# A change to a kernel

A Trainium2 kernel in raw Bass. Each change is traced through the code before it is run; then its result is given, and at the end why.

## The inputs

From the reference program:

~~~python
D_MODEL = 1024
BATCH = 1
SEQ = 256
DEPTH = 2
N_A_LAYERS = DEPTH // 2
N_B_LAYERS = DEPTH - N_A_LAYERS
QB = 128
DA_HEAD_DIM = 64
DA_HEADS = D_MODEL // (2 * DA_HEAD_DIM)
DA_QK = DA_HEADS * 2 * DA_HEAD_DIM
DA_V = DA_HEADS * 2 * DA_HEAD_DIM
DA_IN = 2 * DA_QK + DA_V + DA_V
LAMBDA_INIT = tuple(0.8 - 0.6 * math.exp(-0.3 * l) for l in range(N_A_LAYERS))
SB_HEAD_DIM = 64
SB_HEADS = D_MODEL // SB_HEAD_DIM
SB_W = SB_HEADS * SB_HEAD_DIM
SB_IN = SB_W + SB_W
ROPE_THETA = 500000.0
ROT_DIM = DA_HEAD_DIM // 4
RMS_EPS = 1e-6
N_AB_LAYERS = (DEPTH + 1) // 2
N_C_LAYERS = DEPTH // 2
M_HEADS = 4
M_QK_DIM = 64
M_V_DIM = 128
M_CHUNK = 64
GATE_SOFTCAP = 15.0
G_HEADS = 4
G_K_DIM = 128
G_V_DIM = 128
G_CHUNK = 64
SHORT_CONV = 4
C_HEADS = 8
C_K_DIM = D_MODEL // C_HEADS
C_V_DIM = D_MODEL // C_HEADS
C_CHUNK = 32
D_FF = 2816
FFN_CONV = 3
EPS = 1e-6
M_QK = M_HEADS * M_QK_DIM
M_V = M_HEADS * M_V_DIM
G_QK = G_HEADS * G_K_DIM
G_V = G_HEADS * G_V_DIM
def setup_inputs(seed=0):
    out = dict(first_inputs(seed))
    for name, value in second_inputs(seed + 1).items():
        if name != "x":
            out[name + "_2"] = value
    return out
def setup_inputs(seed=0):
    import zlib
    import numpy as np
    out = dict(_drawn_inputs(seed))
    spreads = {}
    factors = {'a_q_norm': 3.567,
     'a_k_norm': 3.083,
     'a_lk2': 8.0,
     'a_subln': 2.781,
     'kv_norm': 4.094,
     'b_norm': 3.904,
     'norm_gains_2': 3.275,
     'ab_m_norm_2': 8.0,
     'ab_g_a_log_2': 8.0,
     'ab_g_dt_bias_2': 3.098,
     'ab_g_norm_2': 8.0,
     'c_lb_logits_2': 8.0,
     'c_norm_2': 8.0,
     'ffn_conv_b_2': 8.0}
    for name, (base, spread) in spreads.items():
        noise = np.random.default_rng([zlib.crc32(name.encode()), seed]).standard_normal(out[name].shape)
        drawn = base * np.exp(spread * noise) if base else spread * noise
        out[name] = __import__('jax').numpy.asarray(drawn.astype(out[name].dtype))
    for name, factor in factors.items():
        out[name] = (out[name] * factor).astype(out[name].dtype)
    return out
~~~

## The kernel

This version passes the check below. Parts that the changes do not touch are left out, as marked.

~~~python
import itertools
import math
import numpy as np
import concourse.bass as bass
from concourse import mybir
F32 = mybir.dt.float32
F32R = mybir.dt.float32r
I32 = mybir.dt.int32
ALU = mybir.AluOpType
ACT = mybir.ActivationFunctionType
AX = mybir.AxisListType
P = 128
D = 1024
S = 256
ST = S // P
KT = D // P
NC = 512
# ... lines 18 to 36 left out
    at = 0
# ... lines 38 to 49 left out
def _const():
    at = 0
    for name, n in [("causal_neg", P), ("cos", ST * ROT // 2), ("sin", ST * ROT // 2), ("upper", P),
                    ("after", P), ("sb_neg", P), ("neg_ones", P), ("ones", P), ("sb_bias", P), ("stack", 16),
                    ("levels", HB * (len(LEVELS) - 1)), ("ident64", HB), ("select", 4 * P), ("near", 16 * FAR), ("near_ident", NEAR)]:
        CONST[name] = (at, n)
        at += n
    return at
N_CONST = _const()
FIRST_CONST = CONST["upper"][0]
N_FIRST = P + KT
def constant_table():
    t = np.zeros((P, N_CONST), np.float32)
    r, c = np.arange(P)[:, None], np.arange(P)[None, :]
    def put(name, value):
        at, n = CONST[name]
        t[:, at:at + n] = value
    put("upper", r <= c)
    put("after", r > c)
    put("sb_neg", -(r >= c).astype(np.float32))
    put("neg_ones", -1.0)
    put("ones", 1.0)
    put("causal_neg", np.where(c <= r, 0.0, NEG))
    put("sb_bias", np.where(r < c, 0.0, NEG))
    put("stack", r % 16 == np.arange(16)[None, :])
    rb, cb = r % HB, np.arange(HB)[None, :]
    put("levels", np.concatenate([(rb // (2 * n) == cb // (2 * n)) & (rb // n % 2 == 0) & (cb // n % 2 == 1)
                                  for n in LEVELS[:-1]], 1))
    put("ident64", rb == cb)
    half = ROT // 2
    inv = np.power(np.float32(ROPE_THETA), -np.arange(half, dtype=np.float32) / np.float32(half))
    ang = np.arange(S, dtype=np.float32)[:, None] * inv.astype(np.float32)[None, :]
    for name, f in (("cos", np.cos), ("sin", np.sin)):
# ... lines 83 to 89 stand in the diff
    put("near_ident", near == np.arange(NEAR)[None, :])
    return t
PAR = {}
def _par():
    at = 0
    for name, n in [("qk_gain", 2 * DA_DIM), ("lam_in", 4 * DA_DIM), ("gate_bias", 16), ("a_log", 4), ("qk_col", 2)]:
        PAR[name] = (at, n)
        at += n
    return at
N_PAR = _par()
FFN_LAG = 4
HIDDEN = FFN_LAG + 2
def small_parameters(a):
    cols, par = np.zeros((P, 6 * P), np.float32), np.zeros((P, N_PAR), np.float32)
    def put(name, value):
        v = value.reshape(-1, P)
        cols[:, ROW[name]:ROW[name] + v.shape[0]] = v.T
    put("a_norm", a["a_norm"][0])
    put("kv_norm", a["kv_norm"])
    put("b_norm", a["b_norm"][0])
    put("subln", a["a_subln"][0])
    for l in range(2):
        put(f"n{l}0", a["norm_gains_2"][l, 0])
        put(f"n{l}2", a["norm_gains_2"][l, 2])
    put("m_norm", a["ab_m_norm_2"][0])
    put("g_norm", a["ab_g_norm_2"][0])
    put("c_norm", a["c_norm_2"][0])
    put("lb", a["c_lb_logits_2"])
    put("conv_m", a["ab_conv_m_2"][0])
# ... lines 119 to 188 left out
        self.queue, self.done, self.value = queue, nc.alloc_semaphore(f"{name}_done"), {}
# ... lines 190 to 192 left out
    def mark(self, *step):
        self.count += 1
        if step:
            self.value[step] = self.count
        return 1
    def also(self, *step):
        self.value[step] = self.count
    def wait_ge(self, other, *step):
        value = other.value.get(step, 1)
        if self.met.get(other.done.name, 0) < value:
            self.met[other.done.name] = value
            self.q.wait_ge(other.done, value)
def build(nc, a, out):
# ... lines 206 to 238 left out
    psum = nc.alloc_psum_tensor("psum", [P, 8, NC], F32)
    def c_(name, lo=0, hi=None):
        at, n = CONST[name]
        return const[:, at + lo:at + (n if hi is None else hi)]
# ... lines 243 to 266 left out
    def blk(j):
        return slice((j % 2) * P, (j % 2 + 1) * P)
    ident = first[:, 0:P]
# ... lines 270 to 286 left out
    def dve_lo():
# ... lines 288 to 292 left out
        dve.q.tensor_tensor(w_lo[i % SPLIT][:, :], raw[i % RAW][:, :], w_hi[i % SPLIT][:, :].bitcast(F32),
                            ALU.subtract).then_inc(dve.done, dve.mark("lo", i))
# ... lines 295 to 299 left out
    def mm(o, lhs, rhs, start=True, stop=True, loose=False):
        kw = {"skip_group_check": True} if loose else {}
        return pe.q.matmul(o, lhs, rhs, start=start, stop=stop, **kw)
# ... lines 303 to 307 left out
    def tr(o, src, n=P):
        return pe.q.transpose(o, src, ident[0:n, 0:n])
    def pe_idle(n):
        for _ in range(n):
            mm(psum[:, 0, 0:P], ident, ident)
# ... lines 313 to 318 left out
    def pe_quarter(name, c, i, kind, src_t, u, pair, free=(), free1=(), first=False, between=None):
# ... lines 320 to 327 left out
        for b in range(2):
# ... lines 329 to 333 left out
            for kk in range(PK):
                k = i * PK + kk
                if kind == "tokens":
                    last = mm3(psum[:, banks[b], :], [v[:, k, b * P:(b + 1) * P] for v in src_t],
                               (hi[:, kk, :], lo[:, kk, :]), k == 0, k == KT - 1)
                else:
                    if first:
                        pe.wait_ge(dve, u, "lo", i, kk)
                    for f in (2 * b, 2 * b + 1):
                        fs = slice(f * P, (f + 1) * P)
# ... lines 344 to 354 left out
    def token_products(n, i, t, src_t, bank):
        hi, lo = (view(w[n % SPLIT], 0, PK, NC) for w in (w_hi, w_lo))
        for kk in range(PK):
            k = i * PK + kk
            last = mm3(psum[:, bank, :], [v[:, k, t * P:(t + 1) * P] for v in src_t], (hi[:, kk, :], lo[:, kk, :]),
# ... lines 360 to 371 left out
    def act_token_half(name, c, dst, pair, norm=None):
# ... lines 373 to 377 left out
        act.q.activation(dst[:, 0], psum[:, 2 * pair, :], ACT.Copy, scale=scale).then_inc(
            act.done, act.mark("ev", name, c))
    def dve_token_half(name, c, dst, pair, norm=None):
        dve.wait_ge(pe, "half1", name, c)
        if norm:
            dve.wait_ge(act, "rstd", norm, 1)
            dve.q.tensor_scalar(dst[:, 1], psum[:, 2 * pair + 1, :], norm_rstd[norm][1], None, ALU.mult).then_inc(
                dve.done, dve.mark("ev", name, c))
        else:
            dve.q.tensor_copy(dst[:, 1], psum[:, 2 * pair + 1, :]).then_inc(dve.done, dve.mark("ev", name, c))
    def act_feature_half(name, c, dst, pair, scale=1.0):
        act.wait_ge(pe, "half0", name, c)
        act.q.activation(dst[:, 0:2, :], psum[:, 2 * pair, :].rearrange("p (f t) -> p f t", f=2), ACT.Copy,
                         scale=scale).then_inc(act.done, act.mark("ev", name, c))
    def dve_feature_half(name, c, dst, pair, scale=1.0):
        dve.wait_ge(pe, "half1", name, c)
        dve.q.tensor_scalar(dst[:, 2:4, :], psum[:, 2 * pair + 1, :].rearrange("p (f t) -> p f t", f=2), scale, None,
# ... lines 395 to 398 left out
    def act_rstd(sums, n, dst, *step, eps=eps1):
        act.wait_ge(pool, "eps")
        act.q.activation(dst, sums, ACT.Ln, scale=1.0 / n, bias=eps).then_inc(act.done, act.mark("ln", *step))
        act.wait_ge(act, "ln", *step)
        act.q.activation(dst, dst, ACT.Exp, scale=-0.5).then_inc(act.done, act.mark("rstd", *step))
# ... lines 404 to 406 left out
        sums, rstd = norm_sums[name], norm_rstd[name]
# ... lines 408 to 419 left out
    def dve_rms_diag(name):
        for t in range(ST):
            dve.wait_ge(act, "rstd", name, t)
            last = dve.q.tensor_scalar(rms_diag[:, t, :], ident, norm_rstd[name][t], None, ALU.mult)
        last.then_inc(dve.done, dve.mark("rms_diag", name))
    def pe_rms_row(name, bank, *free):
# ... lines 426 to 428 left out
        for t in range(ST):
            last = mm(psum[:, bank, t * P:(t + 1) * P], c_("ones"), rms_diag[:, t, :])
        last.then_inc(pe.done, pe.mark("rms_row", name))
    def dve_rms_row(name, bank):
        dve.wait_ge(pe, "rms_row", name)
        dve.q.tensor_copy(rms_row, psum[:, bank, 0:S]).then_inc(dve.done, dve.mark("rms_row", name))
    def dve_feature_rms(name, c, dst, pair, scale, norm):
        dve.wait_ge(dve, "rms_row", norm)
        for b in range(2):
            dve.wait_ge(pe, f"half{b}", name, c)
            dve.q.scalar_tensor_tensor(dst[:, 2 * b:2 * b + 2, :],
                                       psum[:, 2 * pair + b, :].rearrange("p (f t) -> p f t", f=2), scale,
                                       rms_row.unsqueeze(1).broadcast_to([P, 2, S]), ALU.mult, ALU.mult).then_inc(
                dve.done, dve.mark(EV[b], name, c))
    def pe_feature(name, src, kk, ready, bank=None):
        b = 4 + kk if bank is None else bank
        for step in ready:
            pe.wait_ge(*step)
        for j in range(2):
            for t in range(ST):
                last = tr(psum[:, b, (j * ST + t) * P:(j * ST + t + 1) * P],
# ... lines 450 to 453 left out
    def act_first_features(name, dst, gain):
        act.wait_ge(pe, "turned", name, 0)
        for k in range(2):
            act.q.activation(dst[0][:, k, :], x_turned(k), ACT.Copy, scale=gain(k)).then_inc(
                act.done, act.mark("hi", name, 0, k))
    def dve_first_features(name, dst, gain):
        for k in range(2):
            dve.wait_ge(act, "hi", name, 0, k)
            dve.q.scalar_tensor_tensor(dst[1][:, k, :], x_turned(k), gain(k), dst[0][:, k, :].bitcast(F32), ALU.mult,
                                       ALU.subtract).then_inc(dve.done, dve.mark(name, "lo", 0, k))
        dve.also(name, "lo", 0)
    def act_feature(name, kk, dsts, turned=None, bank=None):
        b = 4 + kk if bank is None else bank
# ... lines 467 to 472 left out
    def dve_feature(name, kk, dsts, bank=None):
        b = 4 + kk if bank is None else bank
        dve.wait_ge(act, "hi", name, kk)
        for (hi, lo), gain in dsts:
            for j in range(2):
                k, x = 2 * kk + j, psum[:, b, j * S:(j + 1) * S]
                if gain:
                    last = dve.q.scalar_tensor_tensor(lo[:, k, :], x, gain(k), hi[:, k, :].bitcast(F32), ALU.mult,
                                                      ALU.subtract)
                else:
                    last = dve.q.tensor_tensor(lo[:, k, :], x, hi[:, k, :].bitcast(F32), ALU.subtract)
# ... lines 484 to 505 left out
    def dve_head_norm(name, dst, o, gates, heads, sq, ready):
        sums, rstd = head_sums[name], head_rstd[name]
        for step in ready:
            dve.wait_ge(*step)
        for t in range(ST):
            dve.q.tensor_tensor(dst[:, t], o[:, t], gates[:, t], ALU.mult).then_inc(dve.done, dve.mark("gated", name, t))
        for t in range(ST):
            dve.wait_ge(act, "square", name, t)
            dve.q.tensor_reduce(sums[:, t, :], sq[:, t], AX.X, ALU.add).then_inc(dve.done, dve.mark("sums", name, t))
        dve.wait_ge(act, "rstd", name)
        for t in range(ST):
            dve.wait_ge(dve, "gated", name, t)
            dve.q.tensor_tensor(dst[:, t], dst[:, t], rstd[:, t, :].unsqueeze(2).broadcast_to([P, heads, P]),
                                ALU.mult).then_inc(dve.done, dve.mark("heads", name, t))
    def dve_add(name, c):
        for t in range(ST):
            dst = x_res[:, t, c * NC:(c + 1) * NC]
            dve.wait_ge(pe, f"half{t}", name, c)
            dve.q.tensor_tensor(dst, psum[:, 2 * c + t, :], dst, ALU.add).then_inc(
# ... lines 525 to 528 left out
    def pool_post_gain(layer, which, *ready):
        for step in ready:
            pool.wait_ge(*step)
        gain = a["norm_gains_2"][layer, which, :].rearrange("(a n) -> a n", a=1).broadcast_to([P, D])
# ... lines 533 to 566 left out
    def act_first_hi(half):
        act.q.wait_ge(arrived[0] if half else in_half, 16)
        cs = slice(half * NC, (half + 1) * NC)
        act.q.activation(w_hi[0][:, cs], raw[0][:, cs], ACT.Copy).then_inc(act.done, act.mark("first_hi", half))
        if half:
            act.also("hi", 0)
    def dve_first_lo(half):
        dve.wait_ge(act, "first_hi", half)
        cs = slice(half * NC, (half + 1) * NC)
        dve.q.tensor_tensor(w_lo[0][:, cs], raw[0][:, cs], w_hi[0][:, cs].bitcast(F32), ALU.subtract).then_inc(
# ... lines 577 to 620 left out
    def sp_x(kk):
        cs = slice(kk * S, (kk + 1) * S)
        sp.q.dma_start(x_res[:, :, cs], a["x"][0].rearrange("(t p) d -> p t d", p=P)[:, :, cs]).then_inc(in_x[kk], 16)
# ... lines 624 to 672 left out
    tile_cols = [slice(0, P), slice(P, 3 * P)]
# ... lines 674 to 679 left out
        at = 4 * A_COLS[c]
# ... lines 681 to 686 left out
    def pe_a_quarter(n):
        c = 3 + n // 4
        pe_quarter("A", c, n % 4, "tokens", u_t, "na", 0, *by_bank(a_evicted(c - 1)))
# ... lines 690 to 711 left out
    def pe_a_turn(c):
# ... lines 713 to 719 left out
        for t in range(ST):
            for j in range(4):
                last = tr(psum[:, b + t, j * P:(j + 1) * P], a_chunk(c)[:, t, j * P:(j + 1) * P])
# ... lines 723 to 747 left out
    def dve_a_rope(c):
        x = a_groups(c)
        if c % 2:
            dve.wait_ge(act, "rstd", "A.qk", c)
            dve.q.tensor_tensor(x, x, qk_rstd[:, c].unsqueeze(3).broadcast_to([P, ST, 8, DA_DIM]), ALU.mult).then_inc(
# ... lines 753 to 756 left out
        for i, part in enumerate((t1, t2, t1, t2)):
            last = dve.q.tensor_tensor(parts[:, i], part, turns[:, c % 2, i].unsqueeze(2).broadcast_to([P, ST, 8, 8]),
# ... lines 759 to 761 left out
        dve.q.tensor_tensor(t1, parts[:, 0], parts[:, 1], ALU.subtract)
        dve.q.tensor_tensor(t2, parts[:, 2], parts[:, 3], ALU.add).then_inc(dve.done, dve.mark("A.rope", c))
    def pe_a_scores(h):
# ... lines 765 to 771 left out
        rows = [slice(64 * c, 64 * c + 64) for c in range(2)]
        for c, r in enumerate(rows):
            mm(sc[:, c, 0:P], qt[r, h, 0:P], kt[r, h, 0:P], True, False, True)
        for c, r in enumerate(rows):
# ... lines 776 to 779 left out
    def pe_a_mixed(h):
# ... lines 781 to 788 left out
        for j in range(3):
            last = tr(bt[:, j * P:(j + 1) * P], mixed[h % 2][:, j * P:(j + 1) * P])
        last.then_inc(pe.done, pe.mark("A.mix_turned", h))
    def pe_a_values(h):
        z, vh = h % 2, slice(h * P, (h + 1) * P)
# ... lines 794 to 847 left out
    def dve_a_out(h):
        dve.wait_ge(pe, "A.value", h)
        dve.q.tensor_tensor(ao_tok[:, :, h * P:(h + 1) * P], bo[:, 0:S].rearrange("p (t n) -> p t n", t=ST),
                            inv[:, h, :, 0].unsqueeze(2).broadcast_to([P, ST, P]), ALU.mult).then_inc(
            dve.done, dve.mark("A.out", h))
    def pair_cols(e):
        return slice(e * S, (e + 1) * S)
# ... lines 855 to 872 left out
    def dve_a_pair_norm(e):
# ... lines 874 to 876 left out
        dve.q.tensor_tensor(y, y, ao_rstd[:, e].unsqueeze(3).broadcast_to([P, ST, 2, P]), ALU.mult).then_inc(
# ... lines 878 to 884 left out
    def pe_a_out(n):
        c, i = A_FIRST[n]
        free = [[(act, "A.mixT", DA_HEADS - 1), (dve, "A.out", DA_HEADS - 1)]] if c else by_bank(a_evicted(7))
        pe_quarter("Ao", c, i, "tokens", u2_t, "ya", c, *free)
    def pe_a():
        pe_a_first()
        for i in range(1, 4):
            pe_quarter("A", 0, i, "tokens", u_t, "na", 0, A_BEFORE[0], between=pe_a_turns if i == 1 else None)
        pe_chunk("A", 1, "tokens", u_t, "na", a_pair(1), A_BEFORE[1])
        for i in range(4):
            pe_quarter("A", 2, i, "tokens", u_t, "na", 0, *by_bank(A_BEFORE[2]))
# ... lines 896 to 929 left out
    def act_a():
# ... lines 931 to 937 left out
        act.q.activation(ident_r[:, :], ident, ACT.Copy)
        act.q.activation(causal_r[:, 0:P], c_("causal_neg"), ACT.Copy)
        act.q.activation(causal_r[:, P:2 * P], ident, ACT.Copy, scale=0.0)
        act.q.activation(causal_r[:, 2 * P:], c_("causal_neg"), ACT.Copy).then_inc(act.done, act.mark("A.causal"))
# ... lines 942 to 1009 left out
    def dve_a_lambda():
        dve.wait_ge(act, "A.lam_e")
        dve.q.tensor_tensor(neg_lam, lam_e[:, 1:2], lam_e[:, 0:1], ALU.subtract).then_inc(
            dve.done, dve.mark("A.neg_lam"))
        dve.wait_ge(dve, "A.neg_lam")
        dve.q.tensor_scalar(neg_lam, neg_lam, LAMBDA_INIT, None, ALU.subtract).then_inc(dve.done, dve.mark("A.lam"))
    def dve_a_parameters():
        dve.q.wait_ge(in_gain, 32)
        for at in (0, 64):
            last = dve.q.memset(qk_col[at:at + ROT, :], 1.0)
        last.then_inc(dve.done, dve.mark("A.qk_col"))
        for i, (name, half) in enumerate((("cos", 0), ("sin", 1), ("sin", 0), ("cos", 1))):
            last = dve.q.tensor_tensor(
                turns[:, :, i], c_(name).rearrange("p (t d) -> p t d", t=ST).unsqueeze(1).broadcast_to([P, 2, ST, 8]),
                qk_gain[:, :, 8 * half:8 * half + 8].unsqueeze(2).broadcast_to([P, 2, ST, 8]), ALU.mult)
# ... lines 1025 to 1136 left out
    def pe_b_quarter(n):
        if n < 16:
            c = 4 + n // 4
            pe_quarter("B", c, n % 4, "tokens" if c < 6 else "features", u_t if c < 6 else u2_t, "nb" if c < 6 else "nb2", 0,
# ... lines 1141 to 1156 left out
    def pe_b_scores(hp):
# ... lines 1158 to 1161 left out
        rows = [slice(64 * c, 64 * c + 64) for c in range(2)]
        for c, r in enumerate(rows):
            mm(zz[:, c, 0:S], kt[r, hp, 0:P], qt[r, hp, :], True, False, True)
        for c, r in enumerate(rows):
            mm(zz[:, c, S:384], kt[r, hp, P:S], qt[r, hp, P:S], False, False, True)
        for c in range(2):
            last = mm(zz[:, c, :].rearrange("p (j n) -> p j n", n=P)[:, 0:3:2, :], ident_r[:, :],
                      sb_bias_r[:, :].unsqueeze(1).broadcast_to([P, 2, P]), False, True, True)
# ... lines 1170 to 1179 left out
    def pe_b_value(hp):
        i, bank = hp % 2, 2 + hp % 2
# ... lines 1182 to 1186 left out
        heads = [(c, slice(64 * c, 64 * c + 64), slice((2 * hp + c) * 64, (2 * hp + c) * 64 + 64)) for c in range(2)]
        for c, r, vh in heads:
            mm(psum[r, bank, 0:S], bv_tok[:, 0, vh], stick[i][:, c, 0:S], True, False, True)
        for c, r, vh in heads:
            last = mm(psum[r, bank, P:S], bv_tok[:, 1, vh], stick[i][:, c, S:384], False, True, True)
        last.then_inc(pe.done, pe.mark("B.value", hp))
    YB_PART = (0, 0, 1, 2)
    def yb_tiles(kk):
        return slice(2 * kk, 2 * kk + 2)
# ... lines 1196 to 1200 left out
    def dve_yb(kk):
        dve.wait_ge(act, "hi", "yb", kk)
        dve.q.tensor_tensor(u2_t[1][:, yb_tiles(kk), :], by_t[:, yb_tiles(kk), :],
                            u2_t[0][:, yb_tiles(kk), :].bitcast(F32), ALU.subtract).then_inc(
# ... lines 1205 to 1215 left out
    def act_b_neg():
        act.q.wait_ge(in_const, 16)
        act.q.activation(sb_neg_r[:, :], c_("sb_neg"), ACT.Copy)
        act.q.activation(neg_ones_r[:, :], c_("neg_ones"), ACT.Copy)
        act.q.activation(sb_bias_r[:, :], c_("sb_bias"), ACT.Copy).then_inc(act.done, act.mark("B.neg"))
# ... lines 1221 to 1245 left out
    def dve_b_soft(hp):
# ... lines 1247 to 1252 left out
        dve.q.tensor_tensor(soft_lo[i][:, :, :], soft[i], soft_hi[i][:, :, :].bitcast(F32), ALU.subtract).then_inc(
            dve.done, dve.mark("B.soft", hp))
    B_PARTS = (slice(0, 4), slice(4, 6), slice(6, 8))
    def dve_b_gated(part):
        tiles = B_PARTS[part]
# ... lines 1258 to 1270 left out
    def dve_lower_bounds():
# ... lines 1272 to 1274 left out
        dve.q.tensor_tensor(lbe, lg, lbm.unsqueeze(1).broadcast_to([P, 2, 8]), ALU.subtract).then_inc(
# ... lines 1276 to 1281 left out
        dve.q.tensor_tensor(lbe, lbe, lbs.unsqueeze(1).broadcast_to([P, 2, 8]), ALU.mult).then_inc(
# ... lines 1283 to 1286 left out
        dve.q.tensor_tensor(lb, lb, lbe[:, 0, :], ALU.subtract).then_inc(dve.done, dve.mark("C.lb5"))
# ... lines 1288 to 1293 left out
    def pe_b():
# ... lines 1295 to 1323 left out
        for n, (c, i) in enumerate(A_OUT):
            pe_quarter("Bo", c, i, "tokens", u2_t, "yb", c,
# ... lines 1326 to 1435 left out
    c_row, b_row = view(big, 5128, S), view(big, 5384, S)
# ... lines 1437 to 1441 left out
    gu, gu_f = view(scr, 0, 4, ST, P), view(scr, 0, 2, NC)
    kd, state = view(scr, 0, 4, P), view(scr, 512, 4, P)
    dg = view(scr, 1024, 8, P)
    attn = view(scr, 2048, 8, P)
    at_ = view(scr, 3072, 8, P)
    at_near, at_far = view(scr, 4096, 8, HB), view(scr, 4608, 8, HB)
    cm = [view(scr, 5120 + i * 512, 8, HB) for i in range(2)]
    v_new, rhs = view(scr, 4096, ST, 4, P), view(scr, 5120, ST, 4, P)
    xb = view(scr, 6144, 2, 2, 4, HB)
    o_raw = view(scr, 6144, ST, 4, P)
    xt = view(scr, 7168, 8, P)
    yy = view(scr, 8192, 8, HB)
    g_sq = view(scr, 8192, ST, 4, P)
    gq, gk, gv = cv[:, 4:8, :], cv[:, 8:12, :], cv[:, 12:16, :]
    g_tok, th = tiny(ST, 16), tiny(ST, 8)
    f_soft, a_pos, a_s, a_s2, a_log1, beta, gate, u_tok, a_tok, enm = [tiny(ST, 4) for _ in range(10)]
    ln_rk, rk, b_rk, eps_q = [tiny(ST, 4) for _ in range(4)]
    ea, eg, b_eg = tiny(4), tiny(4), tiny(4)
    den, nd = tiny(ST, 4), tiny(ST, 4)
    half_rstd = tiny(ST)
    id4 = ident.unsqueeze(1).broadcast_to([P, 4, P])
    LAST = len(LEVELS) - 1
    K_, Q_, V_, M_ = range(4)
    AB_PAIR = (0, 1, 0, 1, 0, 1, 1)
    def quad(buf, q):
        return buf[:, 4 * q:4 * q + 4, :]
    def b4(b):
        return psum[:, b, :].rearrange("p (j n) -> p j n", n=P)
# ... lines 1470 to 1476 stand in the diff
        return v.unsqueeze(2).broadcast_to([P, 4, P])
    def ab_evicted(c):
        return [(dve, "ev", "AB", c)] if c < 4 else [(act, "ev", "AB", c)] if c > 4 else evicted("AB", c)
    AB_FREE = {0: [[(dve, "Bo", "x0", 0)], [(dve, "Bo", "x0", 1)]], 1: [[(dve, "Bo", "x", 0)], [(dve, "Bo", "x", 1)]]}
    def pe_ab_quarter(c, i):
        free = AB_FREE.get(c) or by_bank(ab_evicted(5 if c == 6 else c - 2))
        pe_quarter("AB", c, i, "features" if c < 4 else "tokens", u_t, "n00", AB_PAIR[c], *free)
    def act_gate_w():
        act.q.wait_ge(in_gate_w, 16)
        act.wait_ge(dve, "B.gated", 2)
        act.q.activation(gate_both[:, :, 0, :], gate_w[:, :, :], ACT.Copy).then_inc(act.done, act.mark("AB.gate_w"))
    def dve_gate_w():
        dve.wait_ge(act, "AB.gate_w")
        dve.q.tensor_tensor(gate_both[:, :, 1, :], gate_w[:, :, :], gate_both[:, :, 0, :].bitcast(F32), ALU.subtract).then_inc(
            dve.done, dve.mark("AB.gate_w"))
    def pe_gate_rows():
        pe.wait_ge(dve, "AB.gate_w")
        for k in range(KT):
            if k % 2 == 0:
                pe.wait_ge(dve, "n00", "lo", k // 2)
            both = gate_both[:, k, :, :].rearrange("p a n -> p (a n)")
            mm(psum[0:32, 4, 0:S], both, u_t[0][:, k, :], k == 0, False, True)
            last = mm(psum[0:32, 4, 0:S], both, u_t[1][:, k, :], False, k == KT - 1, True)
        last.then_inc(pe.done, pe.mark("AB.gate_rows"))
    def dve_gate_rows():
        dve.wait_ge(pe, "AB.gate_rows")
        dve.q.tensor_copy(g_row[0:32, :], psum[0:32, 4, 0:S]).then_inc(dve.done, dve.mark("AB.g_row"))
    def pe_gate_tokens():
        pe.wait_ge(dve, "AB.g_row")
        for t in range(ST):
            last = mm(psum[:, 5, t * 16:(t + 1) * 16], g_row[0:32, t * P:(t + 1) * P], c_("stack")[0:32, :])
# ... lines 1508 to 1531 left out
    def dve_gates():
# ... lines 1533 to 1546 left out
        for term in (15, 13, 11, 9, 7, 5, 3):
            dve.wait_ge(dve, "AB.series", term + 2)
            dve.q.scalar_tensor_tensor(a_log1, a_log1, 1.0 / term, a_s2, ALU.add, ALU.mult).then_inc(
                dve.done, dve.mark("AB.series", term))
        dve.wait_ge(dve, "AB.series", 3)
        dve.q.scalar_tensor_tensor(a_log1, a_log1, 1.0, a_s, ALU.add, ALU.mult).then_inc(
            dve.done, dve.mark("AB.series", 1))
        dve.wait_ge(dve, "AB.series", 1)
        dve.q.tensor_scalar(a_log1, a_log1, 2.0, None, ALU.mult).then_inc(dve.done, dve.mark("AB.log1"))
        dve.wait_ge(dve, "AB.log1")
        dve.q.scalar_tensor_tensor(a_log1, g_tok[:, :, 8:12], 0.0, a_log1, ALU.max, ALU.add).then_inc(
            dve.done, dve.mark("AB.softplus"))
        dve.wait_ge(dve, "AB.softplus")
        dve.wait_ge(act, "AB.ea")
        dve.q.scalar_tensor_tensor(gate, a_log1, -1.0, ea.unsqueeze(1).broadcast_to([P, ST, 4]), ALU.mult,
                                   ALU.mult).then_inc(dve.done, dve.mark("AB.gate"))
    def pe_u():
        pe.wait_ge(act, "AB.f_ln")
        pe.wait_ge(dve, "AB.g_row")
        mm(psum[:, 4, 0:4], c_("upper"), f_soft[:, 0, :])
        mm(psum[:, 4, 4:8], c_("ones"), f_soft[:, 0, :], True, False)
        mm(psum[:, 4, 4:8], c_("upper"), f_soft[:, 1, :], False, True).then_inc(pe.done, pe.mark("AB.u"))
    def dve_u():
        dve.wait_ge(pe, "AB.u")
        dve.q.tensor_copy(u_tok, tok_heads(psum[:, 4, 0:8])).then_inc(dve.done, dve.mark("AB.u"))
        dve.wait_ge(dve, "AB.u")
        dve.wait_ge(act, "AB.tanh")
        dve.q.scalar_tensor_tensor(a_tok, th[:, :, 0:4], 15.0, u_tok, ALU.mult, ALU.add).then_inc(
            dve.done, dve.mark("AB.a_tok"))
# ... lines 1576 to 1595 stand in the diff
    CONV = {K_: (8, "conv_g", 12, 4), Q_: (4, "conv_g", 12, 0), V_: (12, "conv_g", 12, 8), M_: (0, "conv_m", 4, 0)}
    def dve_ab_evict(c):
        if c >= 2:
            dve.wait_ge(act, "tap3", c - 2, 3)
            dve.wait_ge(dve, "conv", c - 2)
        dve_feature_rms("AB", c, raw_cv[c % 2], AB_PAIR[c], 1.0, "n00")
    def act_tap3(c):
        tiles, taps, stride, base = CONV[c]
        act.wait_ge(dve, "ev", "AB", c)
        for f in range(4):
            act.q.activation(cv[:, tiles + f, :], raw_cv[c % 2][:, f, :], ACT.Copy,
                             scale=col(taps, 3 * stride + base + f)).then_inc(act.done, act.mark("tap3", c, f))
    def dve_taps_of(c, fs):
        tiles, taps, stride, base = CONV[c]
        for tap in (2, 1, 0):
            back = 3 - tap
            for f in fs:
                if tap == 2:
                    dve.wait_ge(act, "tap3", c, f)
                else:
                    dve.wait_ge(dve, "tap", c, tap + 1, f)
                dst = cv[:, tiles + f, :]
                dve.q.scalar_tensor_tensor(dst[:, back:], raw_cv[c % 2][:, f, 0:S - back],
                                           col(taps, tap * stride + base + f), dst[:, back:], ALU.mult,
                                           ALU.add).then_inc(dve.done, dve.mark("tap", c, tap, f))
        dve.also("conv", c)
    def act_v_product(n):
        tiles, taps, stride, base = CONV[V_]
        if n < 2:
# ... lines 1625 to 1632 left out
    def pool_v_add(n):
# ... lines 1634 to 1637 left out
        dst = gv[:, :, n + 1:]
        pool.q.tensor_tensor(dst, dst, taps_out[n % 2][:, :, 0:S - n - 1], ALU.add).then_inc(
# ... lines 1640 to 1643 left out
        tiles = CONV[c][0]
# ... lines 1645 to 1652 left out
    def pe_ss(c, bank, free):
        pe.wait_ge(act, "AB.sq", c)
        pe.wait_ge(*free)
        for t in range(ST):
            for h in range(4):
                last = mm(psum[:, bank, 8 + t * 4 + h:9 + t * 4 + h], sq_qk[c][:, h, t * P:(t + 1) * P], c_("ones", 0, 1))
        last.then_inc(pe.done, pe.mark("AB.ss", c))
    def pe_gsum():
        pe.wait_ge(pool, "AB.gu")
        pe.wait_ge(dve, "rms_row", "n00")
        for i in range(2):
            last = mm(psum[:, 6 + i, :], c_("after"), gu_f[:, i, :])
        last.then_inc(pe.done, pe.mark("AB.gsum"))
    def pe_eg():
        pe.wait_ge(dve, "AB.gate")
        mm(psum[:, 5, 0:4], c_("upper"), gate[:, 1, :]).then_inc(pe.done, pe.mark("AB.eg"))
    def act_eg():
        act.wait_ge(pe, "AB.eg")
        act.q.activation(eg, psum[:, 5, 0:4], ACT.Exp).then_inc(act.done, act.mark("AB.eg"))
    def act_rk():
        act.wait_ge(pe, "AB.ss", K_)
        act.wait_ge(pool, "eps")
        act.q.activation(ln_rk, tok_heads(psum[:, 5, 8:16]), ACT.Ln, bias=eps1).then_inc(act.done, act.mark("AB.ln_ss"))
        act.wait_ge(act, "AB.ln_ss")
        act.q.activation(ln_rk, ln_rk, ACT.Copy, scale=-0.5).then_inc(act.done, act.mark("AB.ln_rk"))
        act.wait_ge(act, "AB.ln_rk")
        act.q.activation(rk, ln_rk, ACT.Exp).then_inc(act.done, act.mark("AB.rk"))
    def act_dg():
        act.wait_ge(pe, "AB.gsum")
        act.wait_ge(act, "AB.ln_rk")
        for h in range(4):
            for t in range(ST):
                last = act.q.activation(dg[:, 2 * h + t, :], psum[:, 6 + h // 2, (h % 2) * S + t * P:][:, 0:P], ACT.Exp,
                                        bias=ln_rk[:, t, h:h + 1])
            if h % 2:
                last.then_inc(act.done, act.mark("AB.dg", h // 2))
    def dve_b_rk():
        dve.wait_ge(act, "AB.rk")
        dve.wait_ge(dve, "AB.beta")
        dve.q.tensor_tensor(b_rk, beta, rk, ALU.mult).then_inc(dve.done, dve.mark("AB.b_rk"))
        dve.wait_ge(act, "AB.eg")
        dve.wait_ge(dve, "AB.b_rk")
        dve.q.tensor_tensor(b_eg, b_rk[:, 1, :], eg, ALU.mult).then_inc(dve.done, dve.mark("AB.b_eg"))
    def pe_b_rows():
# ... lines 1697 to 1714 stand in the diff
        pe.wait_ge(act, "AB.eg")
        pe.wait_ge(dve, "AB.b_row")
        for j in range(8):
            last = mm(psum[:, 4 + j // 4, (j % 4) * P:(j % 4 + 1) * P], gk[:, j // 2, blk(j)], gk[:, j // 2, blk(j)])
            if j % 4 == 3:
                last.then_inc(pe.done, pe.mark("AB.kk", j // 4))
# ... lines 1721 to 1727 stand in the diff
            dve.wait_ge(dve, "AB.at0", q)
            for dst, g, cols in ((at_near, 0, 0), (at_near, 1, 1), (at_far, 0, 1)):
                r, cols = halves[g], halves[cols]
                last = dve.q.tensor_tensor(quad(dst, q)[halves[side(q, g)]], quad(at_, q)[r, :, cols],
                                           b4(4 + q)[r, :, cols], ALU.mult)
            last.then_inc(dve.done, dve.mark("AB.at", q))
    def pe_kq():
        pe.wait_ge(act, "cv", Q_)
        for q in range(2):
            pe.wait_ge(dve, "AB.at0", q)
            for j in range(4 * q, 4 * q + 4):
                last = mm(psum[:, 6 + q, (j % 4) * P:(j % 4 + 1) * P], gk[:, j // 2, blk(j)], gq[:, j // 2, blk(j)])
            last.then_inc(pe.done, pe.mark("AB.kq", q))
    def pe_k_t():
        pe.wait_ge(dve, "AB.at", 1)
        for h in range(4):
            last = tr(psum[:, 5, h * P:(h + 1) * P], gk[:, h, 0:P])
        last.then_inc(pe.done, pe.mark("AB.k_t"))
    def dve_attn():
        for q in range(2):
            dve.wait_ge(pe, "AB.kq", q)
            dve.q.tensor_tensor(quad(attn, q), quad(dg, q), b4(6 + q), ALU.mult).then_inc(
                dve.done, dve.mark("AB.attn", q))
    def dve_kd():
        dve.wait_ge(pe, "AB.k_t")
        for h in range(4):
            last = dve.q.tensor_scalar(kd[:, h, :], psum[:, 5, h * P:(h + 1) * P], dg[:, 2 * h, P - 1:P], None, ALU.mult)
        last.then_inc(dve.done, dve.mark("AB.kd"))
    def dve_eps_q():
        dve.wait_ge(pe, "AB.ss", Q_)
        dve.q.tensor_scalar(eps_q, tok_heads(psum[:, 4, 8:16]), EPS, P * EPS, ALU.add, ALU.mult).then_inc(
            dve.done, dve.mark("AB.eps_q"))
    halves = (slice(0, HB), slice(HB, P))
# ... lines 1761 to 1768 left out
    def pe_cm_t():
        pe.wait_ge(pool, "AB.cm", 0)
        for q in range(2):
            pe.wait_ge(dve, *(("AB.kd",) if q else ("AB.eps_q",)))
            for j in range(4):
                for g in halves:
                    last = mm(h4(4 + q)[g, j, :], cm[0][g, 4 * q + j, :], ident[g, g])
            last.then_inc(pe.done, pe.mark("AB.cm_t", q))
    def dve_level0():
        id64 = c_("ident64").unsqueeze(1).broadcast_to([P, 4, HB])
# ... lines 1779 to 1806 left out
    def act_yy(i):
        g = slice(0, P) if i < LAST else halves[1]
# ... lines 1809 to 1835 left out
    def dve_xx(i):
        for q in range(2):
            dve.wait_ge(pe, "AB.xy", i, q)
            dst = xb[:, q].rearrange("p x j n -> p (x j n)")
            change = psum[:, 5:7, :].rearrange("p b n -> p (b n)")[:, S:S + NC] if q else psum[:, 7, :]
            dve.q.tensor_tensor(dst, dst, change, ALU.subtract).then_inc(dve.done, dve.mark("AB.xx", i, q))
    def act_xt():
        for q in range(2):
            act.wait_ge(dve, "AB.xx", LAST - 1, q)
        for g in halves:
            last = act.q.activation(xt.rearrange("p (q j) n -> p q j n", q=2)[g, :, :, g], xb[g, :, 1], ACT.Copy)
        last.then_inc(act.done, act.mark("AB.xt"))
    def dve_xt():
        for q in range(2):
            dve.wait_ge(pe, "AB.xy", LAST, q)
            dve.q.tensor_scalar(quad(xt, q)[0:HB, :, HB:P], h4(4 + q)[0:HB], -1.0, None, ALU.mult).then_inc(
                dve.done, dve.mark("AB.xt", q))
    def pool_xt():
        pool.wait_ge(pool, "AB.cm", 5)
        pool.q.memset(xt[HB:P, :, 0:HB], 0.0).then_inc(pool.done, pool.mark("AB.xt0"))
    def pool_cm(i):
        if i == 0:
            for q in range(2):
                pool.wait_ge(dve, "AB.at", q)
        elif i == 2:
            pool.wait_ge(dve, "AB.xx", 0, 1)
            pool.wait_ge(pe, "AB.cm_t", 1)
        elif i > 2:
            pool.wait_ge(pe, "AB.cx", i - 2, 1)
        pool.q.tensor_tensor(cm[i % 2], at_near, level_mask(i).unsqueeze(1).broadcast_to([P, 8, HB]), ALU.mult).then_inc(
            pool.done, pool.mark("AB.cm", i))
# ... lines 1867 to 1873 stand in the diff
        dve.wait_ge(pe, "AB.cb")
        for c in (2, 3):
            dve.wait_ge(dve, "ev", "AB", c)
        dve.wait_ge(dve, "conv", M_)
        dve.wait_ge(act, "tap3", M_, 3)
        dve.wait_ge(act, "AB.product", 2)
        for h in range(M_HEADS):
            cb = psum[:, h // 2, (h % 2) * S:(h % 2 + 1) * S]
            dve.q.tensor_scalar(dm[:, h, 0:S], cb, a_tok[:, 0, h:h + 1], 0.0, ALU.subtract, ALU.max)
            last = dve.q.tensor_scalar(dm[:, h, S:384], cb[:, P:S], a_tok[:, 1, h:h + 1], 0.0, ALU.subtract, ALU.max)
        last.then_inc(dve.done, dve.mark("AB.dm"))
    def act_dm():
        act.wait_ge(dve, "AB.dm")
        act.q.activation(dm, dm, ACT.Exp, scale=-1.0).then_inc(act.done, act.mark("AB.dm"))
    def dve_dm_causal():
        diag = dm.rearrange("p h (j n) -> p h j n", n=P)[:, :, 0:3:2, :]
        dve.wait_ge(act, "AB.dm")
        dve.q.tensor_tensor(diag, diag, c_("upper").unsqueeze(1).unsqueeze(1).broadcast_to([P, 4, 2, P]),
                            ALU.mult).then_inc(dve.done, dve.mark("AB.dm_causal"))
    def pe_m_scores(e):
        pe.wait_ge(act, "cv", M_)
        pe.wait_ge(dve, *(("AB.hm", 0) if e else ("AB.dm",)))
        heads = [(h, slice(64 * (h % 2), 64 * (h % 2) + 64), psum[:, h % 2, 0:384]) for h in (2 * e, 2 * e + 1)]
        for h, r, sc in heads:
            mm(sc[:, 0:S], cv[r, 2 + h // 2, 0:P], cv[r, h // 2, :])
        for h, r, sc in heads:
            mm(sc[:, S:384], cv[r, 2 + h // 2, P:S], cv[r, h // 2, P:S]).then_inc(pe.done, pe.mark("AB.sc", h))
    def dve_m_scores(e):
        dve.wait_ge(dve, "AB.dm_causal")
# ... lines 1903 to 1914 left out
    def dve_m_out(e):
        hs = slice(2 * e, 2 * e + 2)
# ... lines 1917 to 1923 left out
        dve.wait_ge(act, "AB.enm")
        dve.q.tensor_tensor(den[:, :, hs], den[:, :, hs], enm[:, :, hs], ALU.max).then_inc(
# ... lines 1926 to 1929 left out
        for t in range(ST):
            last = dve.q.tensor_tensor(hm[:, t, hs], o[:, t, :, 0:P],
                                       den[:, t, hs].unsqueeze(2).broadcast_to([P, 2, P]), ALU.mult)
# ... lines 1933 to 1948 left out
    def dve_m_heads():
# ... lines 1950 to 1952 left out
        dve.q.tensor_tensor(y, y, head_rstd["M"].unsqueeze(3).broadcast_to([P, ST, 4, P]), ALU.mult).then_inc(
# ... lines 1954 to 1963 left out
        sums = head_sums["G"][:, t, :]
# ... lines 1965 to 1989 left out
    def act_yab(kk):
        act_feature("yab", kk, [(u2_t, gain_of("m_norm"))], bank=YAB_BANK[kk])
    def dve_yab(kk):
        dve_feature("yab", kk, [(u2_t, gain_of("m_norm"))], YAB_BANK[kk])
    def pe_v_t():
        pe.wait_ge(act, "cv", V_)
        for t in range(ST):
            pe.wait_ge(dve, "AB.xx", LAST - 1, 1 - t)
            for h in range(4):
                last = tr(psum[:, 6 + t, h * P:(h + 1) * P], gv[:, h, t * P:(t + 1) * P])
# ... lines 2000 to 2041 left out
    def dve_ks():
# ... lines 2043 to 2048 left out
        dve.q.tensor_tensor(rhs[:, 1], rhs[:, 1], tmp, ALU.subtract).then_inc(dve.done, dve.mark("AB.rhs1"))
# ... lines 2050 to 2071 left out
    def pe_mix0(n):
        c, i = A_OUT[n]
        free = by_bank(ab_evicted(6)) if c else [[(dve, "yab", "lo", 0)], [(dve, "yab", "lo", 1)]]
        pe_quarter("mix0", c, i, "tokens", u2_t, "yab", c, *free)
    def pe_ab():
# ... lines 2077 to 2097 left out
        pe.wait_ge(dve, "AB.c_row")
        pe_eg()
        pe_ss(K_, 5, (dve, "AB.c_row"))
# ... lines 2101 to 2365 left out
    def pool_ab():
# ... lines 2367 to 2371 left out
        pool.q.tensor_tensor(gu, c_("upper").unsqueeze(1).unsqueeze(1).broadcast_to([P, 4, ST, P]),
                             gate.rearrange("p t h -> p h t").unsqueeze(3).broadcast_to([P, 4, ST, P]),
# ... lines 2374 to 2387 left out
        pool.q.tensor_tensor(attn, attn, c_("upper").unsqueeze(1).broadcast_to([P, 8, P]), ALU.mult).then_inc(
# ... lines 2389 to 2395 left out
    def dve_mix_gain(l, c, t):
        cs = slice(c * NC, (c + 1) * NC)
        dve.wait_ge(pe, f"half{t}", f"mix{l}", c)
        dve.q.tensor_tensor(mix_gained[:, t, cs], psum[:, 2 * c + t, :], post_gain[:, cs], ALU.mult).then_inc(
# ... lines 2400 to 2434 left out
    def dve_mix_end(l, name):
        for t in range(ST):
# ... lines 2437 to 2443 left out
            for c in range(2):
                cs = slice(c * NC, (c + 1) * NC)
                dve.wait_ge(dve, "mix_gain", l, c, t)
                dve.q.scalar_tensor_tensor(x_res[:, t, cs], mix_gained[:, t, cs], post_rstd[name][:, t:t + 1],
                                           x_res[:, t, cs], ALU.mult, ALU.add).then_inc(
                    dve.done, dve.mark(name, "x" if c else "x0", t))
    def dve_mix_join(l, name, kk):
        t, cs = ST - 1, slice(kk * S, (kk + 1) * S)
        dve.wait_ge(dve, "mix_gain", l, kk // 2, t)
        dve.q.scalar_tensor_tensor(x_res[:, t, cs], mix_gained[:, t, cs], post_rstd[name][:, t:t + 1],
                                   x_res[:, t, cs], ALU.mult, ALU.add).then_inc(dve.done, dve.mark(name, "join", kk))
        if kk % 2:
            dve.also(name, "x" if kk == 3 else "x0", t)
    def pe_x_turn(norm, t, kk):
        for j in range(2):
            k = 2 * kk + j
            last = tr(x_turned(k)[:, t * P:(t + 1) * P], x_res[:, t, k * P:(k + 1) * P])
# ... lines 2461 to 2484 left out
    def pe_up(l, j, name):
        for part in range(2):
# ... lines 2487 to 2490 left out
            for group in ((0, 1, 2, 3),) if j else ((0, 1), (2, 3)):
# ... lines 2492 to 2496 left out
                for i in range(2):
                    for kk in group:
                        if part + kk // 2 == 0:
                            pe.wait_ge(dve, f"n{l}2", "lo", 0, kk)
                        k, bank = part * KT // 2 + kk, 2 * (j % 2) + i
                        mm(psum[:, bank, :], hi[:, i, kk, :], u_both[:, k, :, :].rearrange("p a s -> p (a s)"), k == 0,
                           False, True)
                for i in range(2):
                    for kk in group:
                        k, bank = part * KT // 2 + kk, 2 * (j % 2) + i
                        last = mm(psum[:, bank, 0:S], lo[:, i, kk, :], u_f[0][:, k, :], False, k == KT - 1, True)
            last.then_inc(pe.done, pe.mark("used", n))
        pe.also("up", l, j)
    def act_up(l, j):
        bank = 2 * (j % 2)
# ... lines 2512 to 2514 left out
        act.q.activation(up_sum[j % 2], psum[:, bank:bank + 2, 0:S], ACT.Copy).then_inc(act.done, act.mark("up", l, j))
    def dve_up_sum(l, j):
        bank = 2 * (j % 2)
        dve.wait_ge(act, "up", l, j)
        dve.q.tensor_tensor(up_sum[j % 2], psum[:, bank:bank + 2, S:2 * S], up_sum[j % 2], ALU.add).then_inc(
# ... lines 2520 to 2522 left out
        dve.q.tensor_tensor(up_sum[j % 2], up_sum[j % 2], rms_row.unsqueeze(1).broadcast_to([P, 2, S]),
# ... lines 2524 to 2559 left out
    def dve_hid(l, j):
        dve.wait_ge(act, "hid", l, j)
        dve.q.tensor_tensor(hid[j % HIDDEN][1][:, :], prod[j % 2], hid[j % HIDDEN][0][:, :].bitcast(F32),
                            ALU.subtract).then_inc(dve.done, dve.mark("hid", l, j))
# ... lines 2564 to 2673 left out
    def dve_ffn_gain(l, t, c):
        cs = slice(c * NC, (c + 1) * NC)
        dve.wait_ge(act, "square", f"f{l}", t, c)
        dve.q.tensor_tensor(ffn_gained[:, t, cs], ffn_out[:, t, cs], post_gain[:, cs], ALU.mult).then_inc(
# ... lines 2678 to 2683 left out
    def dve_ffn_add(l, t, c):
        cs = slice(c * NC, (c + 1) * NC)
        dve.wait_ge(act, "rstd", f"f{l}", t)
        dve.wait_ge(dve, "times_gain", f"f{l}", t, c)
        dve.q.scalar_tensor_tensor(x_res[:, t, cs], ffn_gained[:, t, cs], post_rstd[f"f{l}"][:, t:t + 1],
                                   x_res[:, t, cs], ALU.mult, ALU.add).then_inc(
# ... lines 2690 to 2708 left out
    def dve_ffn_join(l, kk):
        t, cs = ST - 1, slice(kk * S, (kk + 1) * S)
        dve.wait_ge(act, "rstd", f"f{l}", t)
        dve.wait_ge(dve, "times_gain", f"f{l}", t, kk // 2)
        dve.q.scalar_tensor_tensor(x_res[:, t, cs], ffn_gained[:, t, cs], post_rstd[f"f{l}"][:, t:t + 1],
                                   x_res[:, t, cs], ALU.mult, ALU.add).then_inc(
# ... lines 2715 to 2727 left out
        at = 8192 if n == 4 else at + 4096 // n
# ... lines 2729 to 2734 left out
    def heads_of(g):
        return slice(4 * g, 4 * g + 4)
    def group_cols(g):
        return slice(g * NC, (g + 1) * NC)
# ... lines 2739 to 2751 left out
    def pe_c_quarter(n):
        c = n // 4
        free = [[(dve, "up_read", 0, FT - 2), (dve, "up_read", 0, FT - 1)]] if c < 2 else by_bank(c_evicted(c - 2))
        pe_quarter("C", c, n % 4, "features" if c < 4 else "tokens", u_t, "n10", c % 2, *free,
# ... lines 2756 to 2788 left out
    def dve_c_q(g):
        hs = heads_of(g)
        dve.wait_ge(act, "C.silu", g)
        dve.q.tensor_tensor(cq[:, hs, :], cq[:, hs, :], q_scale[:, hs].unsqueeze(2).broadcast_to([P, 4, S]),
# ... lines 2793 to 2810 left out
    def c_whole(n, g, half):
        blocks = whole[n].rearrange("p (g b two) -> p g b two", g=2, two=2)[:, g, :, half]
        return blocks.unsqueeze(2).broadcast_to([P, GB // (2 * n), n])
# ... lines 2814 to 2827 left out
    def dve_c_diag(g):
        dve.wait_ge(pe, "C.diag", g)
        dve.q.tensor_tensor(group_near(g), psum[:, c_bank(1, g), 0:8 * NEAR].rearrange("p (j n) -> p j n", n=NEAR),
                            c_("near_ident").unsqueeze(1).broadcast_to([P, 8, NEAR]), ALU.mult).then_inc(
# ... lines 2832 to 2871 left out
    def dve_c_right(i, g):
# ... lines 2873 to 2877 left out
        dst = c_pair(qd, n, g, 1)
        dve.q.tensor_tensor(dst, dst, c_whole(n, g, 0), ALU.mult).then_inc(dve.done, dve.mark("C.right", i, g))
    def dve_c_left(i, g):
# ... lines 2881 to 2883 left out
        dst = c_pair(kd_f, n, g, 0)
        dve.q.tensor_tensor(dst, dst, c_whole(n, g, 1), ALU.mult).then_inc(dve.done, dve.mark("C.left", i, g))
    def dve_c_kept(i, g):
# ... lines 2887 to 2892 left out
        dst = group_near(g).rearrange("p j (b two n) -> p j b two n", two=2, n=n)[:, :, :, 1, :]
        mask = c_("near", 16 * i, 16 * (i + 1)).rearrange("p (b n) -> p b n", n=n)
        src = psum[:, c_bank(i, g), 0:128].rearrange("p (j b n) -> p j b n", j=8, n=n)
        dve.q.copy_predicated(dst, mask.bitcast(I32).unsqueeze(1).broadcast_to([P, 8, 16 // n, n]), src).then_inc(
            dve.done, dve.mark("C.kept", i, g))
    def act_c_near(g):
        act.wait_ge(dve, "C.kept", FAR - 1, g)
        act.wait_ge(pool, "C.att0")
        for lo in range(0, P, NEAR):
            block = slice(lo, lo + NEAR)
            last = act.q.activation(group_att(g)[block, :, block], group_near(g)[block], ACT.Copy)
        last.then_inc(act.done, act.mark("C.near", g))
    def act_c_kept(i, g):
# ... lines 2906 to 2909 left out
        for b in range(P // (2 * n)):
            rows_in_block = slice(2 * n * b, 2 * n * b + n)
# ... lines 2912 to 2918 left out
    def pe_c_out(g):
# ... lines 2920 to 2923 left out
        for t in range(ST):
            if t == 1:
                pe.wait_ge(act, "C.att1", g)
            for h in range(4 * g, 4 * g + 4):
                o, vh = psum[:, 4 + 2 * g + t, (h % 4) * P:(h % 4 + 1) * P], slice(h * P, (h + 1) * P)
# ... lines 2929 to 2962 left out
    def pe_mix1(n):
        c, i = A_OUT[n]
        pe_quarter("mix1", c, i, "tokens", y_t, "yc", c, *by_bank(c_evicted(6 + c)))
# ... lines 2966 to 3164 left out
    for engine in (pe, act, dve, pool, sp):
# ... lines 3166 to 3182 left out
~~~

## The check

Each version is built for the chip and then run in the instruction-level simulator with its race detector on. The run must end, and the outputs must be finite and agree with the reference within bounds. A version can fail by a data race, a semaphore race, a deadlock, NaN or inf, wrong values, a read of memory that it has not written, or a refusal by the build. The simulator fills memory that was never written with NaN and refuses most reads of bytes that still belong to an earlier tile.

## Change 1, to the kernel above

~~~diff
--- before.py
+++ after.py
@@ -83,7 +83,7 @@
         put(name, f(ang).astype(np.float32).reshape(ST, P, half).transpose(1, 0, 2).reshape(P, -1))
     sel = np.zeros((P, 4, P), np.float32)
     for h in range(4):
-        sel[h, h] = 1.0
+        sel[64 * (h // 2) + h % 2, h] = 1.0
     put("select", sel.reshape(P, -1))
     near, c = np.arange(P)[:, None] % NEAR, np.arange(16)[None, :]
     put("near", np.concatenate([(near // (2 * n) == c // n) & (near // n % 2 == 0) for n in LEVELS[:FAR]], 1))
@@ -1470,7 +1470,13 @@
     def level_mask(i):
         return c_("levels", i * HB, (i + 1) * HB)
     def row_bcast(rows_of, h, dst):
-        return mm(dst, c_("select", h * P, (h + 1) * P)[0:4, :], rows_of[0:4, :])
+        rows = slice(64 * (h // 2), 64 * (h // 2) + 2)
+        return mm(dst, c_("select", h * P, (h + 1) * P)[rows, :], rows_of[rows, :])
+    HEAD_ROWS = 66
+    def head_rows_out(bank, t, tokens):
+        for at in (0, 64):
+            last = mm(psum[at:at + 2, bank, t * P:(t + 1) * P], tokens[:, t, at // 32:at // 32 + 2], ident)
+        return last
     def tok_heads(v):
         return v.rearrange("p (t h) -> p t h", t=ST)
     def over_heads(v):
@@ -1576,20 +1582,23 @@
     def pe_a_rows():
         pe.wait_ge(dve, "AB.a_tok")
         for t in range(ST):
-            last = tr(psum[0:4, 5, t * P:(t + 1) * P], a_tok[:, t, :])
+            last = head_rows_out(5, t, a_tok)
         last.then_inc(pe.done, pe.mark("AB.a_rows"))
     def dve_c_row():
         dve.wait_ge(pe, "AB.a_rows")
-        dve.q.tensor_tensor_scan(c_row[0:4, :], c_("ones")[0:4, 0:1].broadcast_to([4, S]), psum[0:4, 5, 0:S], 0.0,
+        dve.q.tensor_tensor_scan(c_row[0:HEAD_ROWS, :], c_("ones")[0:HEAD_ROWS, 0:1].broadcast_to([HEAD_ROWS, S]),
+                                 psum[0:HEAD_ROWS, 5, 0:S], 0.0,
                                  ALU.mult, ALU.max).then_inc(dve.done, dve.mark("AB.c_row"))
     def pe_c_tokens():
         pe.wait_ge(dve, "AB.c_row")
         for t in range(ST):
-            last = tr(psum[:, 4, t * 4:t * 4 + 4], c_row[0:4, t * P:(t + 1) * P], 4)
+            last = tr(psum[:, 4, t * P:t * P + HEAD_ROWS], c_row[0:HEAD_ROWS, t * P:(t + 1) * P], HEAD_ROWS)
         last.then_inc(pe.done, pe.mark("AB.c_tok"))
     def dve_enm():
         dve.wait_ge(pe, "AB.c_tok")
-        dve.q.tensor_tensor(enm, u_tok, tok_heads(psum[:, 4, 0:8]), ALU.subtract).then_inc(dve.done, dve.mark("AB.enm"))
+        dve.q.tensor_tensor(
+            enm.rearrange("p t (a i) -> p t a i", a=2), u_tok.rearrange("p t (a i) -> p t a i", a=2),
+            psum[:, 4, 0:S].rearrange("p (t a i) -> p t a i", t=ST, a=2)[:, :, :, 0:2], ALU.subtract).then_inc(dve.done, dve.mark("AB.enm"))
     def act_enm():
         act.wait_ge(dve, "AB.enm")
         act.q.activation(enm, enm, ACT.Exp).then_inc(act.done, act.mark("AB.enm"))
@@ -1697,18 +1706,18 @@
         pe.wait_ge(dve, "AB.b_rk")
         pe.wait_ge(dve, "AB.enm")
         for t in range(ST):
-            last = tr(psum[0:4, 4, t * P:(t + 1) * P], b_rk[:, t, :])
+            last = head_rows_out(4, t, b_rk)
         last.then_inc(pe.done, pe.mark("AB.b_rows"))
     def dve_b_rows():
         dve.wait_ge(pe, "AB.b_rows")
-        dve.q.tensor_copy(b_row[0:4, :], psum[0:4, 4, 0:S]).then_inc(dve.done, dve.mark("AB.b_row"))
+        dve.q.tensor_copy(b_row[0:HEAD_ROWS, :], psum[0:HEAD_ROWS, 4, 0:S]).then_inc(dve.done, dve.mark("AB.b_row"))
     def pe_b_bcast():
         pe.wait_ge(dve, "AB.b_row")
-        for q in range(2):
-            pe.wait_ge(act, "AB.dg", q)
-            for h in (2 * q, 2 * q + 1):
-                last = row_bcast(b_row, h, psum[:, 6 + q, (h % 2) * S:(h % 2 + 1) * S])
-            last.then_inc(pe.done, pe.mark("AB.b_bcast", q))
+        pe.wait_ge(act, "AB.dg", 0)
+        pe.wait_ge(act, "AB.dg", 1)
+        for h in (0, 2, 1, 3):
+            last = row_bcast(b_row, h, psum[:, 6 + h // 2, (h % 2) * S:(h % 2 + 1) * S])
+        last.then_inc(pe.done, pe.mark("AB.b_bcast"))
     def pe_kk():
         pe.wait_ge(act, "cv", K_)
         pe.wait_ge(act, "AB.rk")
@@ -1721,7 +1730,7 @@
     def dve_at():
         for q in range(2):
             dve.wait_ge(act, "AB.dg", q)
-            dve.wait_ge(pe, "AB.b_bcast", q)
+            dve.wait_ge(pe, "AB.b_bcast")
             dve.q.tensor_tensor(quad(at_, q), quad(dg, q), b4(6 + q), ALU.mult).then_inc(
                 dve.done, dve.mark("AB.at0", q))
             dve.wait_ge(pe, "AB.kk", q)
@@ -1867,7 +1876,7 @@
     def pe_cb():
         for step in ab_evicted(4):
             pe.wait_ge(*step)
-        for h in range(4):
+        for h in (0, 2, 1, 3):
             last = row_bcast(c_row, h, psum[:, h // 2, (h % 2) * S:(h % 2 + 1) * S])
         last.then_inc(pe.done, pe.mark("AB.cb"))
     def dve_dm():
~~~

### Trace

1. Hunks in order.
 - `sel`: the ones for head h move from partition h to partition 64*(h//2)+h%2. This touches the constant table only.
 - `row_bcast`: K falls from 4 to 2, at partitions 0:2 or 64:66. `HEAD_ROWS = 66` and `head_rows_out` (four small matmuls with `ident`) are new.
 - `pe_a_rows`, `dve_c_row`: bank 5 and `c_row`, now 66 partitions.
 - `pe_c_tokens`, `dve_enm`: bank 4, 66 columns per token tile.
 - `pe_b_rows`, `dve_b_rows`: bank 4 and `b_row`.
 - `pe_b_bcast`: banks 6 and 7, one mark in place of two, head order 0,2,1,3. `dve_at` follows the new mark name.
 - `pe_cb`: head order 0,2,1,3 into banks 0 and 1.

2. Do the head indices agree? In `head_rows_out`, at=0 takes `tokens[:, t, 0:2]` to partitions 0:2. At=64 takes `tokens[:, t, 2:4]`, since 64//32 = 2, to partitions 64:66. The matmul is lhsT.T @ ident, so partition m, column n receives tokens[n, m]. Heads 0..3 land on partitions 0, 1, 64, 65. The new `sel` has ones at (0,0), (1,1), (64,2), (65,3). For h=3, `row_bcast` takes rows 64:66; select row 64 is zero in block 3 and row 65 is one, so `c_row[65]` is broadcast to all 128 partitions. For h=0, rows 0:2 select partition 0. Indices match.

3. Are the new matmuls legal? The stationary operand is [128, 2], the moving one [128, 128], and the output [2, 128] starts at partition 0 or 64, one of the four column positions the Trainium skill allows (TensorE: Matmul & The Clock Gate). `pe_b_value` already writes `psum[r, bank, ...]` at 64 with K=128. K=2 operands at partition 64 both start at 64, so lhsT and rhs agree on the row tile. Shapes are [2,128] and [2,256], giving [128,256] at 1 KiB, inside a bank.

4. Do the start flags clear something needed? `mm` defaults to start=True, stop=True. The outputs at partitions 0:2 and 64:66 lie in quadrants 0 and 2. The t=1 matmul clears bits in the quadrant that t=0 used, but bits only, not data, and nothing accumulates. Columns 0:128 stay readable.

5. The scan reads `psum[0:HEAD_ROWS, 5, 0:S]`, while `head_rows_out` writes only 0:2 and 64:66. Who wrote partitions 2..63? This is the suspicious read. `pe_gate_tokens` writes `psum[:, 5, t * 16:(t + 1) * 16]` on all partitions, which covers columns 0:32 only. Columns 32:256 need an earlier writer. `pe_feature` has `b = 4 + kk if bank is None else bank` and fills all four 128-column blocks from [128,128] transposes, so kk=1 with the default bank fills bank 5 over every partition. Its call sites are left out, but the printed default and the attention stages that use the upper banks beforehand make a never-written bank 5 unlikely. Those values are finite products of a passing kernel. PE wrote them, and the wait on `"AB.a_rows"` is later in the same PE order, so the read is ordered.

6. Can those stale rows reach a result? `c_row[2:64]` becomes a running max of 0 and the stale values, finite. `pe_c_tokens` transposes 66 rows against `ident[0:66, 0:66]`; column m comes from row m. `dve_enm` reads `(t a i)` with t=2, a=2, i=64, columns 0:2 of each: columns 0, 1, 64, 65, then 128, 129, 192, 193. Those are heads 0..3 for both tiles. `row_bcast` uses only rows 0:2 and 64:66. Stale rows are carried and dropped.

7. `enm` and `u_tok` are `tiny(ST, 4)`, split as a=2, i=2, so head 2a+i meets column 64a+i. All three operands are [128, 2, 2, 2], with one tensor input from PSUM. Order and shape agree.

8. Does the wider `c_tok` write destroy live columns of bank 4? It covers 0:66 and 128:194, while `dve_eps_q` reads `psum[:, 4, 8:16]`, filled by `pe_ss(Q_, ...)`. If that sum were placed early, it would be overwritten. `pe_kk` later writes all of banks 4 and 5, and `pe_cm_t` waits on `"AB.eps_q"` before it refills bank 4, so the Q sum belongs after `AB.at`. The call order of `pe_ss(Q_, ...)` is left out. The old `pe_b_rows` already overwrote columns 8:16 on partitions 0:4, which an early sum would not have survived. The U values in 0:8 were read by `dve_u` before `a_tok`, which precedes `a_rows`, `c_row` and `c_tok`.

9. Bank 5 after the scan: `pe.wait_ge(dve, "AB.c_row")` stands before `pe_eg()`, and `pe_ss(K_, 5, (dve, "AB.c_row"))` repeats it. No PE write meets the scan.

10. `dve_b_rows` copies `psum[0:66, 4, 0:S]`. Columns 0:66 and 128:194 were filled on all partitions by `c_tok`. Columns 66:128 and 194:256 outside the head rows hold older data, with `pe_feature` at kk=0 and, on partitions 0:32, `pe_gate_rows` as printed writers. `pe_b_rows` waits for `AB.enm` before writing, and `pe_kk` waits for `AB.b_row` before refilling the bank. The stale rows of `b_row` are never selected.

11. Row tiles can collide: two unordered TensorE writes from different row tiles of one tiling mode into one bank and quadrant can raise an error, by the PSUM page of the Trainium skill. Heads 0,2,1,3 go to banks 6,7,6,7, with row tiles 0,64,0,64. Bank 6 sees only tile 0 and bank 7 only tile 64. In `pe_cb` the banks are 0,1,0,1 with the same pairing. Earlier full-height writes to banks 6 and 7 (`pe_gsum`) are finished, because both `AB.dg` waits stand first. Banks 0 and 1 are freed by `ab_evicted(4)`. `pe_kk`, next on PE, writes 4 and 5. No bank mixes tiles.

12. Semaphores: `pe_b_bcast` marks once, on h=3. The TensorE page says matmuls complete in program order, so one increment covers all four. `dve_at` waits for `("AB.b_bcast",)` on both trips, and the second is already met. A printed waiter on the old step with q does not exist; a missing step would fall to value 1, and left-out lines cannot be checked for one.

13. Can the earlier wait for `AB.dg` 1 form a cycle? `act_dg` waits for `AB.gsum` and `AB.ln_rk` once and then runs both halves. Neither depends on `b_bcast` or on `dve_at`. No cycle.

14. Do `c_row` and `b_row` have room for 66 partitions? `view(big, 5128, S)` and `view(big, 5384, S)` are adjacent column ranges, 5128:5384 and 5384:5640. Sharing by partition range alone would need a left-out view; none is printed.

15. Weighing: indexing, bank use, marks and row tiles all close. The riskiest new access is the scan over partitions 2..63 of bank 5, closed by `pe_feature`'s default bank for initialised data and by the `dve_enm` slices and `row_bcast` rows for values. The remaining doubt is in left-out call sites. A pass is forecast.

Verdict before the run: it passes the check (chance of passing: 82 in 100).

### Result

The version passed the check.

## Why change 1 passed

A near version failed with a data race:

~~~text
PsumBankConflict: PSUM bank conflict (core 0): PE WRITE(psum) and the earlier PE WRITE(psum) both use PSUM bank 4, partitions 0-31, and nothing orders them: the earlier instruction is PE instruction #1843 and engine PE is only synchronized with PE instructions through #1792. PSUM collision: two Tensor Engine matmuls from different row tiles (stationary operands at SBUF partitions 0 and 64, tiling mode 32x128) write the same PSUM bank quadrant (partitions 0-127 and 0-127) without ordering. The PE array runs different row tiles of one tiling mode concurrently; on trn2 this is NRT error 1004 (PSUM_COLLISION) at 4 or more fp32 columns per matmul and silently wrong sums at 1-2 columns.
[cut]
~~~

From that version to this one:

~~~diff
--- before.py
+++ after.py
@@ -1593,11 +1593,11 @@
         pe.wait_ge(dve, "AB.c_row")
         for t in range(ST):
-            for at in (0, 64):
-                r, cs = slice(at, at + 2), slice(t * 4 + at // 32, t * 4 + at // 32 + 2)
-                last = pe.q.transpose(psum[:, 4, cs], c_row[r, t * P:(t + 1) * P], ident[r, r])
+            last = tr(psum[:, 4, t * P:t * P + HEAD_ROWS], c_row[0:HEAD_ROWS, t * P:(t + 1) * P], HEAD_ROWS)
         last.then_inc(pe.done, pe.mark("AB.c_tok"))
     def dve_enm():
         dve.wait_ge(pe, "AB.c_tok")
-        dve.q.tensor_tensor(enm, u_tok, tok_heads(psum[:, 4, 0:8]), ALU.subtract).then_inc(dve.done, dve.mark("AB.enm"))
+        dve.q.tensor_tensor(
+            enm.rearrange("p t (a i) -> p t a i", a=2), u_tok.rearrange("p t (a i) -> p t a i", a=2),
+            psum[:, 4, 0:S].rearrange("p (t a i) -> p t a i", t=ST, a=2)[:, :, :, 0:2], ALU.subtract).then_inc(dve.done, dve.mark("AB.enm"))
     def act_enm():
         act.wait_ge(dve, "AB.enm")
~~~

The easiest place to break was two row tiles writing one PSUM bank and quadrant at the same time. Splitting the heads over partitions 0:2 and 64:66 gives the K=2 matmuls stationary operands at partitions 0 and 64, so two of them from different row tiles can run concurrently on the array.

The near version did this in `pe_c_tokens`: for `at in (0, 64)` it transposed `c_row[r, ...]` into `psum[:, 4, cs]`, both row tiles into bank 4 over all partitions. Its message names exactly that: stationary operands at partitions 0 and 64, bank 4, PE ordered only through #1792.

Here `tr(psum[:, 4, t * P:t * P + HEAD_ROWS], c_row[0:HEAD_ROWS, ...], HEAD_ROWS)` reads one 66-partition operand from partition 0, so the two row tiles no longer share the bank; `dve_enm` picks columns 0:2 of each 64-wide group.

The broadcasts keep the two-tile form but give each row tile its own bank: `psum[:, 6 + h // 2, ...]` and `psum[:, h // 2, ...]`, with `rows = slice(64 * (h // 2), 64 * (h // 2) + 2)`. The deciding rule is in the PSUM skill page and in the message: different row tiles of one tiling mode may not write one bank quadrant unordered.

On a chip. No chip run of this version is shown, and a pass in the simulator leaves that open.

The trace in hindsight. The forecast was right. Step 11 decided it for the broadcasts: banks 6,7,6,7 and 0,1,0,1 against row tiles 0,64,0,64. It did not apply the test to `pe_c_tokens`, where the near version failed; the single 66-row operand closes it.

Step 1 gives `head_rows_out` four matmuls, but one call issues two, so four is the count over both token tiles. Step 8 goes too far in "The old `pe_b_rows` already overwrote columns 8:16 on partitions 0:4, which an early sum would not have survived": an early sum that `dve_eps_q` had read before `pe_b_rows` wrote would have survived, and the printed lines do not place that read.

Steps 5 and 10 rest on left-out calls for who wrote banks 5 and 4 on the unused partitions; the pass settles in the simulator that those reads were not of unwritten memory. Steps 8, 12 and 14 also leaned on left-out lines, and the pass settles their doubts there too.

To carry over. When a change splits a small-K matmul or transpose over partition groups starting at 0 and 64, list the PSUM bank and quadrants each row tile writes and check that no unordered pair shares one; one operand spanning both groups avoids the pair.
